# A change to a kernel

A Trainium2 kernel in Tile. Each change is traced through the code before it is run; then its result is given, and at the end why.

## The inputs

From the reference program:

~~~python
D_MODEL = 1024
BATCH = 1
SEQ = 512
DEPTH = 1
MEM_LEN = 256
CHUNK = 128
A_GROUPS = 8
A_WIDTH = D_MODEL
A_GROUP_DIM = A_WIDTH // A_GROUPS
SB_HEADS = 8
SB_HEAD_DIM = D_MODEL // SB_HEADS
SB_WIDTH = SB_HEADS * SB_HEAD_DIM
Q_BLOCK = 128
MEM_HEADS = 4
MEM_HEAD_DIM = 128
MEM_WIDTH = MEM_HEADS * MEM_HEAD_DIM
N_EXPERTS = 64
TOP_K = 8
N_GROUPS = 8
TOPK_GROUPS = 4
EXPERT_HIDDEN = 256
SHARED_HIDDEN = 256
ROUTED_SCALE = 2.5
MOE_BLOCK = 256
LN_EPS = 1e-5
ALPHA = (2 * DEPTH) ** 0.25
BETA = (8 * DEPTH) ** -0.25
IN_WIDTH = 2 * A_WIDTH + 3 * SB_WIDTH + 2 * D_MODEL
kernel_name = "hybrid_gmlp_stickbreak_mem_moe_deepnorm"
_drawn_inputs = setup_inputs
def setup_inputs(seed: int = 0) -> dict:
    key = jax.random.key(seed)
    ks = jax.random.split(key, 32)
    f32 = jnp.float32
    def nrm(k, shape, scale):
        return jax.random.normal(k, shape, f32) * scale
    return {
        "x": nrm(ks[0], (BATCH, SEQ, D_MODEL), 1.0),
        "mem": nrm(ks[1], (BATCH, MEM_LEN, D_MODEL), 1.0),
        "ln_in_g": 1.0 + nrm(ks[2], (D_MODEL,), 0.02),
        "ln_in_b": nrm(ks[3], (D_MODEL,), 0.02),
        "w_in": nrm(ks[4], (DEPTH, D_MODEL, IN_WIDTH), D_MODEL ** -0.5),
        "b_in": nrm(ks[5], (DEPTH, IN_WIDTH), 0.02),
        "ln_v_g": 1.0 + nrm(ks[6], (DEPTH, A_WIDTH), 0.02),
        "ln_v_b": nrm(ks[7], (DEPTH, A_WIDTH), 0.02),
        "w_spatial": nrm(ks[8], (DEPTH, A_GROUPS, CHUNK, CHUNK), CHUNK ** -0.5),
        "b_spatial": 1.0 + nrm(ks[9], (DEPTH, A_GROUPS, CHUNK), 0.02),
        "w_out": nrm(ks[10], (DEPTH, D_MODEL, D_MODEL), BETA * D_MODEL ** -0.5),
        "ln1_g": 1.0 + nrm(ks[11], (DEPTH, D_MODEL), 0.02),
        "ln1_b": nrm(ks[12], (DEPTH, D_MODEL), 0.02),
        "w_mem_q": nrm(ks[13], (DEPTH, D_MODEL, MEM_WIDTH), D_MODEL ** -0.5),
        "w_mem_kv": nrm(ks[14], (DEPTH, D_MODEL, 2 * MEM_WIDTH), D_MODEL ** -0.5),
        "w_mem_o": nrm(ks[15], (DEPTH, MEM_WIDTH, D_MODEL), BETA * MEM_WIDTH ** -0.5),
        "ln2_g": 1.0 + nrm(ks[16], (DEPTH, D_MODEL), 0.02),
        "ln2_b": nrm(ks[17], (DEPTH, D_MODEL), 0.02),
        "w_router": nrm(ks[18], (DEPTH, D_MODEL, N_EXPERTS), D_MODEL ** -0.5),
        "router_bias": nrm(ks[19], (DEPTH, N_EXPERTS), 0.01),
        "w_exp_gate": nrm(ks[20], (DEPTH, N_EXPERTS, D_MODEL, EXPERT_HIDDEN), D_MODEL ** -0.5),
        "w_exp_up": nrm(ks[21], (DEPTH, N_EXPERTS, D_MODEL, EXPERT_HIDDEN), D_MODEL ** -0.5),
        "w_exp_down": nrm(ks[22], (DEPTH, N_EXPERTS, EXPERT_HIDDEN, D_MODEL), BETA * EXPERT_HIDDEN ** -0.5),
        "w_sh_gate": nrm(ks[23], (DEPTH, D_MODEL, SHARED_HIDDEN), D_MODEL ** -0.5),
        "w_sh_up": nrm(ks[24], (DEPTH, D_MODEL, SHARED_HIDDEN), D_MODEL ** -0.5),
        "w_sh_down": nrm(ks[25], (DEPTH, SHARED_HIDDEN, D_MODEL), BETA * SHARED_HIDDEN ** -0.5),
        "ln3_g": 1.0 + nrm(ks[26], (DEPTH, D_MODEL), 0.02),
        "ln3_b": nrm(ks[27], (DEPTH, D_MODEL), 0.02),
    }
def setup_inputs(seed=0):
    import zlib
    import numpy as np
    out = dict(_drawn_inputs(seed))
    spreads = {}
    factors = {'ln_v_g': 3.783, 'ln_v_b': 4.184, 'b_spatial': 4.178, 'ln3_g': 2.801, 'ln3_b': 3.118}
    for name, (base, spread) in spreads.items():
        noise = np.random.default_rng([zlib.crc32(name.encode()), seed]).standard_normal(out[name].shape)
        drawn = base * np.exp(spread * noise) if base else spread * noise
        out[name] = __import__('jax').numpy.asarray(drawn.astype(out[name].dtype))
    for name, factor in factors.items():
        out[name] = (out[name] * factor).astype(out[name].dtype)
    return out
~~~

## The kernel

This version passes the check below. Parts that the changes do not touch are left out, as marked.

~~~python
from contextlib import ExitStack
from itertools import chain
import concourse.bass as bass
import concourse.tile as tile
from concourse import mybir
from concourse.masks import make_identity
from concourse._compat import with_exitstack
FT = mybir.dt.float32
FR = mybir.dt.float32r
BF = mybir.dt.bfloat16
I32 = mybir.dt.int32
AF = mybir.ActivationFunctionType
OP = mybir.AluOpType
PSUM = bass.MemoryType.PSUM
DRAM = bass.MemoryType.DRAM
T = 512
D = 1024
KC = 8
NCH = 4
H = 8
MH = 4
ML = 256
NE = 64
EH = 256
ALPHA = 2.0 ** 0.25
EPS = 1e-5
SCALE = 128.0 ** -0.5
NEG = -1e30
RA, RP, RX = 3, 7, 10
XT = ("x01", "x23", "t01")
@with_exitstack
def decoder_layer(ctx: ExitStack, tc: tile.TileContext, I, out, dbg=None):
    nc = tc.nc
    dbg = dbg or {}
    cp = ctx.enter_context(tc.tile_pool(name="cp", bufs=1, reuse_waits="tile"))
    wq = ctx.enter_context(tc.tile_pool(name="wq", bufs=4, reuse_waits="tile"))
    pp = ctx.enter_context(tc.tile_pool(name="pp", bufs=1, space=PSUM))
    dp = ctx.enter_context(tc.tile_pool(name="dp", bufs=1, space=DRAM))
    sm = ctx.enter_context(tc.tile_pool(name="sm", bufs=4, reuse_waits="tile"))
    wr = ctx.enter_context(tc.tile_pool(name="wr", bufs=1, reuse_waits="tile"))
    ring = Ring(wr, 4)
    xx = ctx.enter_context(tc.tile_pool(name="xx", bufs=1, reuse_waits="tile"))
    xl = ctx.enter_context(tc.tile_pool(name="xl", bufs=1, reuse_waits="tile"))
    xp_ctx = ctx.enter_context(ExitStack())
    xp = xp_ctx.enter_context(tc.tile_pool(name="xp", bufs=1, reuse_waits="tile"))
    x2d = dp.tile([T, D], FT, name="x2d")
    accs = [dp.tile([T, D], FT, name="acc%d" % i) for i in range(2)]
    x2dv = x2d.rearrange("(c t) d -> t c d", t=128)
    accv = [a.rearrange("(c t) d -> t c d", t=128) for a in accs]
    def row_pair(name, tag):
        t = xx.tile([128, 2, D], FT, name=name, tag=tag)
        return [t[:, i] for i in range(2)]
    def accps(i=None):
        return pp.tile([128, 512], FT, name="acc", tag="a", bufs=4)
    def trps():
        return pp.tile([128, 512], FT, name="trp", tag="b", bufs=2)
    def zps():
        return pp.tile([128, 512], FT, name="zp", tag="c", bufs=2)
    idf = cp.tile([128, 128], FT, name="idf")
    make_identity(nc, idf)
    mhalf = cp.tile([128, 80], FT, name="mhalf")[:, 0:1]
    nc.vector.memset(mhalf, -0.5)
    def bcast(src, n):
        return bass.AP(tensor=src.tensor, offset=src.offset, ap=[[0, 128], [1, n]])
    def split(hi, lo, src):
        return nc.scalar.copy(hi, src), nc.vector.tensor_sub(lo, src, hi.bitcast(FT))
    def mm3(ps, s, m, start, stop):
        nc.tensor.matmul(ps, s[0], m[0], start=start, stop=False)
        nc.tensor.matmul(ps, s[0], m[1], start=False, stop=False)
        nc.tensor.matmul(ps, s[1], m[0], start=False, stop=stop)
    def wpieces(view, K, N):
        per = min(K, 2048 // N)
        kk = max(1, 1024 // N)
        raw = []
        for k0 in range(0, K, per):
            raw.append(ring.tile([128, per, N]))
            nc.sync.dma_start(raw[-1], view[:, k0:k0 + per])
        for k0, r in zip(range(0, K, per), raw):
            for k1 in range(0, per, kk):
                hi = wq.tile([128, kk, N], FR, name="whi", tag="h")
                lo = wq.tile([128, kk, N], FR, name="wlo", tag="l")
                split(hi, lo, r[:, k1:k1 + kk])
                for j in range(kk):
                    yield k0 + k1 + j, (hi[:, j], lo[:, j])
    def resident(view, K, N):
        return [w for _, w in wpieces(view, K, N)]
    def ln_load(g, b):
        gt, bt = row_pair("ln", "t01")
        nc.sync.dma_start(gt, bcast(g, D))
        nc.sync.dma_start(bt, bcast(b, D))
        return gt, bt
    def centred(dst, src, g):
        st = sm.tile([128, 2, 6], FT, name="st", tag="st")
        for j in range(2):
            nc.vector.bn_stats(st[:, j], src[:, j * 512:(j + 1) * 512])
        mv = sm.tile([128, 2], FT, name="mv", tag="mv")
        nc.vector.bn_aggr(mv, st)
        rs = sm.tile([128, 1], FT, name="rs", tag="rs")
        nc.vector.tensor_scalar(rs, mv[:, 1:2], EPS, None, op0=OP.add)
        nc.gpsimd.tensor_tensor(rs, rs, mhalf, op=OP.pow)
        nc.vector.scalar_tensor_tensor(dst, src, mv[:, 0:1], g, op0=OP.subtract, op1=OP.mult)
        return rs
    def layer_norm(dst, src, gb):
        rs = centred(dst, src, gb[0])
        nc.vector.scalar_tensor_tensor(dst, dst, rs, gb[1], op0=OP.mult, op1=OP.add)
    xTh = xp.tile([128, KC, T], FR, name="xTh", tag="xTh")
    xTl = xl.tile([128, KC, T], FR, name="xTl", tag="xTl")
    X = row_pair("X01", "x01") + row_pair("X23", "x23")
    def residual(c, n0, ps, sums, scale=ALPHA):
        sl = X[c][:, n0:n0 + 512]
        nc.vector.scalar_tensor_tensor(sl, sl, scale, ps, op0=OP.mult, op1=OP.add,
                                       accum_out=sums[:, c, n0 // 512:n0 // 512 + 1])
    def norm_in(c, gb, junk):
        nm = sm.tile([128, 1], FT, name="nm", tag="nm")
        nc.scalar.activation(junk, X[c], AF.Identity, accum_out=nm)
        nc.vector.tensor_scalar(nm, nm, -1.0 / D, None, op0=OP.mult)
        return norm_tail(c, nm, gb, junk)
    def residual_norm(c, sums, gb, junk):
        nm = sm.tile([128, 1], FT, name="nm", tag="nm")
        nc.vector.tensor_scalar(nm, sums[:, c, 0:1], sums[:, c, 1:2], -1.0 / D, op0=OP.add, op1=OP.mult)
        return norm_tail(c, nm, gb, junk)
    def norm_tail(c, nm, gb, junk):
        sq = sm.tile([128, 1], FT, name="sq", tag="sq")
        nc.scalar.activation(junk, X[c], AF.Square, bias=nm, accum_out=sq)
        nc.vector.tensor_scalar(sq, sq, 1.0 / D, EPS, op0=OP.mult, op1=OP.add)
        nc.gpsimd.tensor_tensor(sq, sq, mhalf, op=OP.pow)
        nc.vector.scalar_tensor_tensor(X[c], X[c], nm, gb[0], op0=OP.add, op1=OP.mult)
        if gb[1] is None:
            return sq
        return nc.vector.scalar_tensor_tensor(X[c], X[c], sq, gb[1], op0=OP.mult, op1=OP.add)
    def xs(k, c):
        return xTh[:, k, c * 128:(c + 1) * 128], xTl[:, k, c * 128:(c + 1) * 128]
    def xm(k):
        return xTh[:, k], xTl[:, k]
    def transpose_split(hi, lo, src, c):
        sv = src.rearrange("t (p k) -> t k p", k=KC)
        for k0 in range(0, KC, 4):
            ps = trps().rearrange("p (k t) -> p k t", k=4)
            for k in range(4):
                nc.tensor.transpose(ps[:, k], sv[:, k0 + k], idf)
            sl = (slice(None), slice(k0, k0 + 4), slice(c * 128, (c + 1) * 128))
            last = split(hi[sl], lo[sl], ps)
        return last
    Kf = xx.tile([128, MH, ML], FT, name="Kf", tag="t2")
    Vf = xx.tile([128, 2, 512], FT, name="Vf", tag="t3")
    xv = I["x"][0].rearrange("(c t) d -> t c d", t=128)
    with tc.tile_pool(name="pk", bufs=1, reuse_waits="tile") as pk:
        mth = pk.tile([128, KC, ML], FR, name="mth")
        mtl = pk.tile([128, KC, ML], FR, name="mtl")
        mts = []
        w_kv = I["w_mem_kv"][0].rearrange("(p k) n -> p k n", k=KC)
        for c in range(2):
            mt = pk.tile([128, D], FT, name="mt", tag="mt", bufs=2)
            nc.sync.dma_start(mt, I["mem"][0, c * 128:(c + 1) * 128])
            mts.append(mt)
        for c in range(2):
            on_act, on_dve = transpose_split(mth, mtl, mts[c], c)
# ... lines 158 to 163 left out
        junk = pk.tile([128, D], FT, name="junk")
        brow = pk.tile([56, 128], FT, name="brow")
        acc = [accps() for _ in range(MH)]
        for k, w in chain([w0], wk):
            if k == 4:
# ... lines 169 to 174 left out
        bps = zps()
        nc.tensor.transpose(bps[:, 0:56], brow, idf[0:56, 0:56])
        bcol = cp.tile([128, 56], FT, name="bcol")
        nc.vector.tensor_copy(bcol, bps[:, 0:56])
        for c in range(NCH):
            norm_in(c, gb, junk)
            transpose_split(xTh, xTl, X[c], c)
        acc = [accps() for _ in range(2)]
        for k, w in wpieces(w_kv[:, :, 512:1024], KC, 512):
            for c in range(2):
# ... lines 185 to 189 left out
    def proj_tok(view, N, evac):
        acc = [accps() for _ in range(NCH)]
        for k, w in wpieces(view, KC, N):
            for c in range(NCH):
                mm3(acc[c][:, 0:N], xs(k, c), w, k == 0, k == KC - 1)
        for c in range(NCH):
            evac(c, acc[c][:, 0:N])
    def proj_feat(view, N, evac):
        nb = N // 128
        acc = [accps() for _ in range(nb)]
        for k, w in wpieces(view, KC, N):
            for j in range(nb):
                s = (w[0][:, j * 128:(j + 1) * 128], w[1][:, j * 128:(j + 1) * 128])
                mm3(acc[j], s, xm(k), k == 0, k == KC - 1)
        for j in range(nb):
            evac(j, acc[j])
    nmask = cp.tile([128, 128], FT, name="nmask")
# ... lines 207 to 209 left out
    ones = cp.tile([128, 1], FT, name="ones")
    nc.vector.memset(ones, 1.0)
    yp_ctx = ctx.enter_context(ExitStack())
    yq = yp_ctx.enter_context(tc.tile_pool(name="yq", bufs=1, reuse_waits="tile"))
    Y = [yq.tile([128, T], FT, name="Y%d" % h, tag="y%d" % h) for h in range(H)]
    with tc.tile_pool(name="pb", bufs=1, reuse_waits="tile") as pb:
        ATh = pb.tile([128, NCH, T], FR, name="ATh")
        ATl = pb.tile([128, NCH, T], FR, name="ATl")
        nc.vector.memset(ATh[:, 3, 256:384].bitcast(FT), 0.0)
        nc.vector.memset(ATl[:, 3, 256:384].bitcast(FT), 0.0)
        def fm_split(tag, base, dst):
            def evac(j, ps):
                hi = pb.tile([128, T], FR, name=tag + "h", tag=tag + "h", bufs=2)
                lo = pb.tile([128, T], FR, name=tag + "l", tag=tag + "l", bufs=2)
                b = bcol[:, base + j:base + j + 1]
                nc.scalar.activation(hi, ps, AF.Identity, bias=b)
                nc.vector.scalar_tensor_tensor(lo, ps, b, hi.bitcast(FT), op0=OP.add, op1=OP.subtract)
                dst.append((hi, lo))
            return evac
        def attend(h, q, k, v):
            for i in range(NCH):
# ... lines 231 to 233 left out
                zp = zps()
                mm3(zp[:, 0:nn], (q[0][:, tq], q[1][:, tq]), (k[0][:, 0:nn], k[1][:, 0:nn]), True, True)
                nc.vector.tensor_tensor(zp[:, tq], zp[:, tq], nmask, op=OP.add)
                be = pb.tile([128, T], FT, name="be", tag="be", bufs=2)
                sy = pb.tile([128, T + 1], FT, name="sy", tag="sy", bufs=1)
                qq = pb.tile([128, T], FT, name="qq", tag="qq", bufs=1)
# ... lines 240 to 246 left out
                for j in range(i + 1):
                    nc.tensor.transpose(ps[:, j], be[:, j * 128:(j + 1) * 128], idf)
                split(ATh[:, 0:i + 1, tq], ATl[:, 0:i + 1, tq], ps[:, 0:i + 1])
            yp = zps()
# ... lines 251 to 255 left out
        for hp in range(H // 2):
# ... lines 257 to 260 left out
            vh = pb.tile([128, NCH, 256], FR, name="vh", tag="vh")
            vl = pb.tile([128, NCH, 256], FR, name="vl", tag="vl")
            bvb = pb.tile([128, 256], FT, name="bvb", tag="bvb", bufs=2)
            nc.scalar.dma_start(bvb, bcast(I["b_in"][0, 4 * D + c0:4 * D + c0 + 256], 256))
            def v_evac(c, ps):
                nc.vector.tensor_tensor(ps, ps, bvb, op=OP.add)
                split(vh[:, c], vl[:, c], ps)
            proj_tok(w_in[:, :, 4 * D + c0:4 * D + c0 + 256], 256, v_evac)
            def gate_evac(j, ps):
                h = 2 * hp + j
                nc.scalar.activation(Y[h], ps, AF.Sigmoid, bias=bcol[:, 48 + h:49 + h])
# ... lines 272 to 276 left out
    up = up_ctx.enter_context(tc.tile_pool(name="up", bufs=1, reuse_waits="tile"))
    U = [up.tile([128, T], FT, name="U%d" % h, tag="u%d" % h) for h in range(H)]
    with tc.tile_pool(name="pa", bufs=1, reuse_waits="tile") as pa:
        V = pa.tile([128, NCH, D], FT, name="V")
        bva = pa.tile([128, D], FT, name="bva")
        nc.scalar.dma_start(bva, bcast(I["b_in"][0, D:2 * D], D))
        bsp = pa.tile([128, H, 128], FT, name="bsp")
        nc.scalar.dma_start(bsp.rearrange("p g t -> p (g t)"), bcast(I["b_spatial"][0], D))
        wsp = pa.tile([128, H, 128], FT, name="wsp")
        nc.scalar.dma_start(wsp, I["w_spatial"][0].rearrange("g t s -> t g s"))
        gbv = ln_load(I["ln_v_g"], I["ln_v_b"])
        def v_block(n0):
            def evac(c, ps):
                sl = V[:, c, n0:n0 + 512]
                nc.vector.tensor_tensor(sl, ps, bva[:, n0:n0 + 512], op=OP.add)
                nc.scalar.activation(sl, sl, AF.Gelu)
            proj_tok(w_in[:, :, D + n0:D + n0 + 512], 512, evac)
        def u_block(n0):
            def evac(j, ps):
                h = n0 // 128 + j
                nc.scalar.activation(U[h], ps, AF.Gelu, bias=bcol[:, h:h + 1])
            proj_feat(w_in[:, :, n0:n0 + 512], 512, evac)
        v_block(0)
        v_block(512)
        wT = pa.tile([128, H, 128], FT, name="wT")
# ... lines 302 to 304 left out
        for g0 in range(0, H, 4):
            ps = trps().rearrange("p (k t) -> p k t", k=4)
            for g in range(4):
                nc.tensor.transpose(ps[:, g], wsp[:, g0 + g], idf)
            nc.vector.tensor_copy(wT[:, g0:g0 + 4], ps)
        for c in range(NCH):
# ... lines 311 to 313 left out
        for g in range(H):
            ps = zps().rearrange("p (c t) -> p c t", c=NCH)
            for c in range(NCH):
                nc.tensor.matmul(ps[:, c], V[:, c, g * 128:(g + 1) * 128], wT[:, g],
                                 start=True, stop=True)
            tm = pa.tile([128, NCH, 128], FT, name="tm", tag="tm", bufs=2)
            nc.vector.tensor_tensor(tm, ps, bsp[:, g][:, None, :].to_broadcast([128, NCH, 128]), op=OP.add)
            uv = U[g].rearrange("p (c t) -> p c t", c=NCH)
            nc.vector.tensor_tensor(uv, uv, tm, op=OP.mult)
    w2x = ctx.enter_context(tc.tile_pool(name="w2x", bufs=1, side="right", reuse_waits="tile"))
    kv_ctx = ctx.enter_context(ExitStack())
    kvp = kv_ctx.enter_context(tc.tile_pool(name="kvp", bufs=1, side="right", reuse_waits="tile"))
    KTh = kvp.tile([128, MH, ML], FR, name="KTh")
    KTl = kvp.tile([128, MH, ML], FR, name="KTl")
    Vl = kvp.tile([128, 2, 512], FR, name="Vl")
    with tc.tile_pool(name="pm", bufs=1, reuse_waits="tile") as pm:
        gb1 = ln_load(I["ln1_g"], I["ln1_b"])
        M = []
        def ga_block(n0):
            def evac(j, ps):
                h = n0 // 128 + j
                sg = pm.tile([128, T], FT, name="sg", tag="sg", bufs=2)
                nc.scalar.activation(sg, ps, AF.Sigmoid, bias=bcol[:, 40 + h:41 + h])
                nc.vector.tensor_tensor(sg, sg, U[h], op=OP.mult)
                nc.vector.tensor_tensor(sg, sg, Y[h], op=OP.add)
                M.append((up.tile([128, T], FR, name="Mh%d" % h, tag="u%d" % h),
                          yq.tile([128, T], FR, name="Ml%d" % h, tag="y%d" % h)))
                split(*M[h], sg)
                if "mT" in dbg:
                    nc.sync.dma_start(dbg["mT"][h * 128:(h + 1) * 128], sg)
            proj_feat(w_in[:, :, 5 * D + n0:5 * D + n0 + 512], 512, evac)
        ga_block(0)
        ga_block(512)
        split(KTh, KTl, Kf)
        Vh = xx.tile([128, 2, 512], FR, name="Vh", tag="t2")
        split(Vh, Vl, Vf)
        w_out = I["w_out"][0].rearrange("(k p) n -> p k n", p=128)
        sums = pm.tile([128, NCH, 2], FT, name="sums")
        junk = pm.tile([128, D], BF, name="junk")
        acc = [accps() for _ in range(NCH)]
        for k, w in wpieces(w_out[:, :, 0:512], KC, 512):
            for c in range(NCH):
                cs = slice(c * 128, (c + 1) * 128)
                mm3(acc[c], (M[k][0][:, cs], M[k][1][:, cs]), w, k == 0, k == KC - 1)
        for c in range(NCH):
            residual(c, 0, acc[c], sums)
        wo = resident(w_out[:, :, 512:1024], KC, 512)
        for c in range(NCH):
            cs = slice(c * 128, (c + 1) * 128)
            ps = accps()
            for k in range(KC):
                mm3(ps, (M[k][0][:, cs], M[k][1][:, cs]), wo[k], k == 0, k == KC - 1)
            residual(c, 512, ps, sums)
            residual_norm(c, sums, gb1, junk)
            transpose_split(xTh, xTl, X[c], c)
    up_ctx.close()
    yp_ctx.close()
    if "x1" in dbg:
        [nc.sync.dma_start(dbg["x1"][c * 128:(c + 1) * 128], X[c]) for c in range(NCH)]
    ring.add(w2x, 2)
    rp_ctx = ctx.enter_context(ExitStack())
    rt = rp_ctx.enter_context(tc.tile_pool(name="rt", bufs=1, reuse_waits="tile"))
    iota1 = cp.tile([128, 128], FT, name="iota1")
    for a in range(2):
        nc.gpsimd.iota(iota1[:, 64 * a:64 * a + 64].rearrange("p (x b y) -> p x b y", x=2, b=8),
                       pattern=[[64, 2], [1, 8], [16, 4]], base=1 + 8 * a, channel_multiplier=0,
                       allow_small_or_imprecise_dtypes=True)
    posm = cp.tile([128, NCH, NE], FT, name="posm")
    PL = 5
    pay = cp.tile([128, NCH, NE, PL], BF, name="pay")
    cnt = cp.tile([128, NE], FT, name="cnt")
    wroh = rt.tile([128, KC, NE], FR, name="wroh")
    wrol = rt.tile([128, KC, NE], FR, name="wrol")
    rb = rt.tile([128, NE], FT, name="rb")
    nc.scalar.dma_start(rb, bcast(I["router_bias"], NE))
    before = rt.tile([128, 128], BF, name="before")
    nc.vector.memset(before, 1.0)
    nc.gpsimd.affine_select(before, before, pattern=[[1, 128]], base=0, channel_multiplier=-1,
                            compare_op=OP.is_gt, fill=0.0)
    onesb = rt.tile([128, 128], BF, name="onesb")
    nc.vector.memset(onesb, 1.0)
    nc.gpsimd.iota(pay[:, :, :, 0], pattern=[[0, NCH], [0, NE]], base=0, channel_multiplier=1,
                   allow_small_or_imprecise_dtypes=True)
    nc.gpsimd.iota(pay[:, :, :, 1], pattern=[[128, NCH], [0, NE]], base=-1024, channel_multiplier=0,
                   allow_small_or_imprecise_dtypes=True)
    Mb = rt.tile([128, NCH, NE], BF, name="Mb")
    W = rt.tile([128, NCH, NE], FT, name="W")
    G12 = rt.tile([128, NCH, 12], FT, name="G12")
    nc.vector.memset(G12, NEG)
    g8 = rt.tile([128, NCH, 8], FT, name="g8")
    def scores(c0):
# ... lines 405 to 408 left out
        lTs = rt.tile([NE, 256], FT, name="lTs")
        nc.scalar.copy(lTs, lT)
        lg = zps()[:, 0:2 * NE].rearrange("p (c e) -> p c e", c=2)
        for i in range(2):
            nc.tensor.transpose(lg[:, i], lTs[:, i * 128:(i + 1) * 128], idf[0:NE, 0:NE])
        sc = rt.tile([128, 2, NE], FT, name="sc")
        nc.scalar.activation(sc, lg, AF.Sigmoid)
        return sc
    def choose(c0, sc):
        cc = slice(c0, c0 + 2)
        se = rt.tile([128, 2, NE], FT, name="se")
        nc.vector.tensor_tensor(se, sc, rb[:, None, :].to_broadcast([128, 2, NE]), op=OP.add)
        m8 = rt.tile([128, 2, 8, 8], FT, name="m8")
# ... lines 422 to 428 left out
        gr = rt.tile([128, 2, 12], FT, name="gr")
        for i in range(2):
            nc.vector.match_replace(gr[:, i], g8[:, c0 + i], G12[:, c0 + i], -NEG)
        gk = rt.tile([128, 2, 8], FT, name="gk")
# ... lines 433 to 436 left out
        t8 = rt.tile([128, 2, 8], FT, name="t8")
        su = rt.tile([128, 2], FT, name="su2")
# ... lines 439 to 452 left out
    with tc.tile_pool(name="pc", bufs=1, reuse_waits="tile") as pc:
        gb2 = ln_load(I["ln2_g"], I["ln2_b"])
        wro = pc.tile([128, KC, NE], FT, name="wro")
        nc.scalar.dma_start(wro, I["w_router"][0].rearrange("(p k) n -> p k n", k=KC))
        split(wroh, wrol, wro)
        sums = pc.tile([128, NCH, 2], FT, name="sums")
        junk = pc.tile([128, D], BF, name="junk")
        QTh = pc.tile([128, MH, T], FR, name="QTh")
        QTl = pc.tile([128, MH, T], FR, name="QTl")
        wqm = resident(I["w_mem_q"][0].rearrange("(p k) n -> p k n", k=KC), KC, 512)
        def mem_q(hf, j):
            hs = slice(hf * 256, (hf + 1) * 256)
            js = slice(j * 128, (j + 1) * 128)
            ps = accps()[:, 0:256]
            for k in range(KC):
                mm3(ps, (wqm[k][0][:, js], wqm[k][1][:, js]), (xTh[:, k, hs], xTl[:, k, hs]),
                    k == 0, k == KC - 1)
            nc.scalar.activation(QTh[:, j, hs], ps, AF.Copy, scale=-SCALE)
            nc.vector.scalar_tensor_tensor(QTl[:, j, hs], ps, -SCALE, QTh[:, j, hs].bitcast(FT),
                                           op0=OP.mult, op1=OP.subtract)
        def softmax(hf, h):
            exs = []
            for c in range(2):
                cs = slice(hf * 256 + c * 128, hf * 256 + (c + 1) * 128)
                zp = zps()
                mm3(zp[:, 0:ML], (QTh[:, h, cs], QTl[:, h, cs]), (KTh[:, h], KTl[:, h]), True, True)
                mx = sm.tile([128, 1], FT, name="mx", tag="mx")
                nc.vector.tensor_reduce(out=mx, in_=zp[:, 0:ML], op=OP.min, axis=mybir.AxisListType.X)
                ex = pc.tile([128, ML], FT, name="ex", tag="ex", bufs=3)
                su = sm.tile([128, 1], FT, name="su", tag="su")
                nc.scalar.activation(ex, zp[:, 0:ML], AF.Exp, scale=-1.0, bias=mx, accum_out=su)
                nc.vector.reciprocal(su, su)
                nc.vector.tensor_scalar(ex, ex, su, None, op0=OP.mult)
                exs.append(ex)
            return exs
        def weights_T(exs):
            PTh = pc.tile([128, 2, 256], FR, name="PTh", tag="PTh", bufs=2)
            PTl = pc.tile([128, 2, 256], FR, name="PTl", tag="PTl", bufs=2)
            ps = trps().rearrange("p (j t) -> p j t", j=2)
            for c in range(2):
                for j in range(2):
                    nc.tensor.transpose(ps[:, j, c * 128:(c + 1) * 128], exs[c][:, j * 128:(j + 1) * 128], idf)
            split(PTh, PTl, ps)
            return PTh, PTl
        def values(hf, h, P):
            hs = slice(hf * 256, (hf + 1) * 256)
            op = accps()[:, 0:256]
            ds_ = slice(h * 128, (h + 1) * 128)
            for j in range(2):
                mm3(op, (Vh[:, j, ds_], Vl[:, j, ds_]), (P[0][:, j], P[1][:, j]), j == 0, j == 1)
            split(QTh[:, h, hs], QTl[:, h, hs], op)
        def mem_o(c, n0):
            cs = slice(c * 128, (c + 1) * 128)
            ps = accps()
            for k in range(MH):
                w = (wo[k][0][:, n0:n0 + 512], wo[k][1][:, n0:n0 + 512])
                mm3(ps, (QTh[:, k, cs], QTl[:, k, cs]), w, k == 0, k == MH - 1)
            residual(c, n0, ps, sums)
        def norm(c):
            last = residual_norm(c, sums, gb2, junk)
            nc.scalar.dma_start(x2dv[:, c], X[c])
            return last
        def finish(c):
            last = transpose_split(xTh, xTl, X[c], c)
            ax = pc.tile([128, D], FT, name="ax", tag="ax", bufs=1)
            nc.scalar.activation(ax, X[c], AF.Copy, scale=ALPHA)
            nc.scalar.dma_start(accv[0][:, c], ax)
            return last
        for j in range(MH - 1):
            mem_q(0, j)
        fill = [lambda j=j: mem_q(1, j) for j in range(MH)]
        wo = []
        def load_wo():
            wo.extend(resident(I["w_mem_o"][0].rearrange("(k p) n -> p k n", p=128), MH, D))
# ... lines 527 to 532 left out
        for i, (hf, h) in enumerate(heads):
            P = weights_T(z)
            if i + 1 < len(heads):
                z = softmax(*heads[i + 1])
            fill[i]()
# ... lines 538 to 549 left out
        sc = scores(0)
        last = finish(3)
        with tc.issue_after(last[1].ins):
            choose(0, sc)
        choose(2, scores(2))
# ... lines 555 to 559 left out
    for c in range(NCH):
        o = pps[:, c * NE:(c + 1) * NE]
        nc.tensor.matmul(o, before, Mb[:, c], start=True, stop=c == 0)
        for cc in range(c):
            nc.tensor.matmul(o, onesb, Mb[:, cc], start=False, stop=cc == c - 1)
    nc.vector.scalar_tensor_tensor(posm, pps[:, 0:NCH * NE].rearrange("p (c e) -> p c e", c=NCH), 1.0, Mb,
                                   op0=OP.add, op1=OP.mult)
    cps = zps()
    for c in range(NCH):
        nc.tensor.matmul(cps[:, 0:NE], onesb, Mb[:, c], start=c == 0, stop=c == NCH - 1)
    nc.vector.tensor_copy(cnt, cps[:, 0:NE])
    def shared(between):
        with tc.tile_pool(name="sh", bufs=1, reuse_waits="tile") as sh:
            HTh = sh.tile([128, 2, T], FR, name="HTh")
            HTl = sh.tile([128, 2, T], FR, name="HTl")
            wsg = resident(I["w_sh_gate"][0].rearrange("(p k) n -> p k n", k=KC), KC, EH)
            wsu = resident(I["w_sh_up"][0].rearrange("(p k) n -> p k n", k=KC), KC, EH)
            for hf in range(2):
                hs = slice(hf * 256, (hf + 1) * 256)
                for j in range(2):
                    js = slice(j * 128, (j + 1) * 128)
                    pg, pu = accps()[:, 0:256], accps()[:, 0:256]
                    for w, ps in ((wsg, pg), (wsu, pu)):
                        for k in range(KC):
                            mm3(ps, (w[k][0][:, js], w[k][1][:, js]), (xTh[:, k, hs], xTl[:, k, hs]),
                                k == 0, k == KC - 1)
                    SG = sh.tile([128, 256], FT, name="SG", tag="SG", bufs=2)
# ... lines 587 to 590 left out
            stage = xp.tile([128, NCH, D], FT, name="stage", tag="xTh")
            wsd = ring.tile([128, 2, D])
            nc.sync.dma_start(wsd, I["w_sh_down"][0].rearrange("(k p) n -> p k n", p=128))
            for n0 in (0, 512):
                hi = wq.tile([128, 2, 512], FR, name="shi", tag="h")
                lo = wq.tile([128, 2, 512], FR, name="slo", tag="l")
                split(hi, lo, wsd[:, :, n0:n0 + 512])
                for c in range(NCH):
                    cs = slice(c * 128, (c + 1) * 128)
                    ps = accps()
                    for k in range(2):
                        mm3(ps, (HTh[:, k, cs], HTl[:, k, cs]), (hi[:, k], lo[:, k]), k == 0, k == 1)
                    nc.scalar.copy(stage[:, c, n0:n0 + 512], ps)
                    if n0:
                        nc.scalar.dma_start(accv[1][:, c], stage[:, c])
    kv_ctx.close()
    w2a = ctx.enter_context(tc.tile_pool(name="w2a", bufs=1, side="right", reuse_waits="tile"))
    ea = ctx.enter_context(tc.tile_pool(name="ea", bufs=2, side="right", reuse_waits="tile"))
    late = []
    mark = [None]
    xgs = []
    for i in range(4):
        t = ea.tile([128, D], FT, name="xg%d" % i, tag="xg%d" % i, bufs=1)
        nc.gpsimd.memset(t, 0.0)
        xgs.append(t)
    def gather(idx):
        xg = xgs.pop(0)
        nc.gpsimd.indirect_dma_start(out=xg, out_offset=None, in_=x2d,
                                     in_offset=bass.IndirectOffsetOnAxis(ap=idx, axis=0),
                                     bounds_check=T - 1, oob_is_err=False)
        return xg
    def load_gu(gate_v, up_v):
        halves = []
        for k0 in (0, 4):
            t = ring.tile([128, 2, 4, EH])
            for j, v in enumerate((gate_v, up_v)):
                nc.sync.dma_start(t[:, j], v[:, k0:k0 + 4])
            halves.append(t)
        return halves
    def load_d(down_v):
        t = ring.tile([128, 2, D])
        nc.sync.dma_start(t, down_v)
        return t
    def block_x(xg, slot):
        xb = late[1][:, slot]
        transpose_split(xb[:, :, 0], xb[:, :, 1], xg, 0)
        xgs.append(xg)
    def block_up(wgu, slot, half, hp):
        x = late[1][:, slot]
        for k0 in range(4 * half, 4 * half + 4, 2):
            hi = wq.tile([128, 2, 2, EH], FR, name="ehi", tag="h")
            lo = wq.tile([128, 2, 2, EH], FR, name="elo", tag="l")
            split(hi, lo, wgu[half][:, :, k0 - 4 * half:k0 - 4 * half + 2].rearrange("p g k n -> p k g n"))
            for j in range(2):
                k = k0 + j
                m = (hi[:, j].rearrange("p g n -> p (g n)"), lo[:, j].rearrange("p g n -> p (g n)"))
                mm3(hp, (x[:, k, 0], x[:, k, 1]), m, k == 0, k == KC - 1)
    def block_h(hp, gate):
        hh = late[0].tile([128, EH], FT, name="hh", tag="hh")
        nc.scalar.activation(hh, hp[:, 0:EH], AF.Silu)
        mark[0] = nc.vector.scalar_tensor_tensor(hh, hp[:, EH:2 * EH], gate, hh, op0=OP.mult, op1=OP.mult)
        hv = hh.rearrange("t (p k) -> t k p", k=2)
        hps = zps().rearrange("p (k t) -> p k t", k=4)
        for k in range(2):
            nc.tensor.transpose(hps[:, k], hv[:, k], idf)
        hth = late[0].tile([128, 2, 128], FR, name="hth", tag="hth")
        htl = late[0].tile([128, 2, 128], FR, name="htl", tag="htl")
        split(hth, htl, hps[:, 0:2])
        return hth, htl
    def down_split(wd):
        w = []
        for k in range(2):
            hi = wq.tile([128, D], FR, name="dhi", tag="h")
            lo = wq.tile([128, D], FR, name="dlo", tag="l")
            split(hi, lo, wd[:, k])
            w.append((hi, lo))
        return w
    def down(w, h):
        yps = [accps(), accps()]
        for k in range(2):
            for j in range(2):
                js = slice(j * 512, (j + 1) * 512)
                mm3(yps[j], (h[0][:, k], h[1][:, k]), (w[k][0][:, js], w[k][1][:, js]), k == 0, k == 1)
        return yps
    def block_keep(yps, idx):
        tok = sm.tile([128, 1], FT, name="tok", tag="nm")
        nc.vector.tensor_copy(tok, idx)
        if not ohs:
            o = ring.tile([128, 4, T], FR)
            ohs.extend(o[:, i] for i in range(4))
        oh = ohs.pop(0)
        y = ring.tile([128, 2, D], FR)
        hi, lo = y[:, 0], y[:, 1]
        nc.vector.tensor_scalar(oh, iotaT, tok, None, op0=OP.is_equal)
        for j in range(2):
            js = slice(j * 512, (j + 1) * 512)
            split(hi[:, js], lo[:, js], yps[j])
        return oh, hi, lo
    def kept_rows(kept, c, n0, more=None):
        ps = accps()
        last = 2 * len(kept) - 1
        i = 0
        if more:
            nc.tensor.matmul(ps, idf, more[c][:, n0:n0 + 512], start=True, stop=False)
            i, last = 1, last + 1
        for oh, hi, lo in kept:
            for y in (hi, lo):
                nc.tensor.matmul(ps, oh[:, c * 128:(c + 1) * 128], y[:, n0:n0 + 512], start=i == 0, stop=i == last)
                i += 1
        return ps
    def block_down(w, h, idx, acc):
        yps = down(w, h)
        ys = late[0].tile([128, D], FT, name="ys", tag="ys")
        nc.scalar.copy(ys[:, 0:512], yps[0])
        nc.scalar.copy(ys[:, 512:1024], yps[1])
        nc.gpsimd.indirect_dma_start(out=accs[acc], out_offset=bass.IndirectOffsetOnAxis(ap=idx, axis=0),
                                     in_=ys, in_offset=None, bounds_check=T - 1, oob_is_err=False,
                                     compute_op=OP.add)
    EB = 8
    idxs = ea.tile([128, NE + 1], I32, name="idxs", bufs=1)
    gates = ea.tile([128, NE + 1], FT, name="gates", bufs=1)
    def finish_lists(lps, e0, n):
        sl = slice(e0, e0 + n)
        gl = ea.tile([128, 2, EB], FT, name="gl", tag="gl")
        nc.vector.tensor_copy(gl[:, :, 0:n], lps[:, :, 0:4:2].rearrange("p e j -> p j e"))
        nc.vector.scalar_tensor_tensor(idxs[:, sl], lps[:, :, 1], 1024.0, gl[:, 0, 0:n], op0=OP.add, op1=OP.add)
        nc.vector.tensor_tensor(gl[:, 1, 0:n], gl[:, 1, 0:n], lps[:, :, 3], op=OP.add)
        mark[0] = nc.vector.tensor_tensor(gates[:, sl], gl[:, 1, 0:n], lps[:, :, 4], op=OP.add)
    def entry(e):
        i = column[e]
        return idxs[:, i:i + 1], gates[:, i:i + 1]
    t3 = xx.tile([128, 2048], BF, name="io2", tag="t3")
    iotab = t3[:, 0:128].rearrange("p (s i) -> p s i", i=2)
    nc.vector.tensor_copy(t3[:, 0:128], iota1)
    posb = t3[:, 128:128 + NE * NCH * 2].rearrange("p (e c i) -> p e c i", c=NCH, i=2)
    for i in range(2):
        nc.vector.tensor_copy(posb[:, :, :, i].rearrange("p e c -> p c e"), posm)
    def lists(es):
        n = len(es)
        lps = zps()[:, 0:n * PL].rearrange("p (e j) -> p e j", e=n)
        for i in range(0, n, 2):
            e = es[i]
            oh = ea.tile([128, 2 * NCH, 64, 2], BF, name="oh", tag="oh")
            nc.vector.tensor_tensor(oh, iotab[:, None].to_broadcast([128, 2 * NCH, 64, 2]),
                                    posb[:, e:e + 2].rearrange("p e c i -> p (e c) i")[:, :, None, :]
                                    .to_broadcast([128, 2 * NCH, 64, 2]), op=OP.is_equal)
            for j in range(2):
                for c in range(NCH):
                    nc.tensor.matmul(lps[:, i + j], oh[:, j * NCH + c].rearrange("p s i -> p (s i)"),
                                     pay[:, c, e + j], start=c == 0, stop=c == NCH - 1)
        finish_lists(lps, column[es[0]], n)
    queue = list(range(NE))
    column = {e: i for i, e in enumerate(queue + [None])}
    plain = list(queue)
    queue.insert(NE - 8, None)
    fetch = list(queue)
    wg_v = I["w_exp_gate"][0].rearrange("e (p k) n -> p e k n", k=KC)
    wu_v = I["w_exp_up"][0].rearrange("e (p k) n -> p e k n", k=KC)
    wd_v = I["w_exp_down"][0].rearrange("e (p k) n -> p e k n", k=2)
    oend = cp.tile([128, NE], FT, name="oend")
    obeg = cp.tile([128, NE], FT, name="obeg")
    jj = cp.tile([128, 1], FT, name="jj")
    novi = cp.tile([1, 1], I32, name="novi")
    def overflow_tables():
        nc.vector.tensor_scalar(obeg, cnt, 128.0, None, op0=OP.is_gt)
        for lim in (256.0, 384.0):
            nc.vector.scalar_tensor_tensor(obeg, cnt, lim, obeg, op0=OP.is_gt, op1=OP.add)
        nc.vector.tensor_tensor_scan(oend, obeg, ones.to_broadcast([128, NE]), 0.0, op0=OP.add, op1=OP.mult)
        nc.vector.tensor_tensor(obeg, oend, obeg, op=OP.subtract)
        nc.vector.memset(jj, 0.0)
        nc.vector.tensor_scalar(novi, oend[0:1, NE - 1:NE], 1.0, None, op0=OP.max)
    def overflow_list(op_):
        t1 = op_.tile([128, NE], FT, name="t1")
        eid = op_.tile([128, 1], FT, name="eid")
        nc.vector.scalar_tensor_tensor(t1, oend, jj, ones.to_broadcast([128, NE]), op0=OP.is_le, op1=OP.mult,
                                       accum_out=eid)
        eii = op_.tile([1, 1], I32, name="eii")
        nc.vector.tensor_scalar(eii, eid[0:1], float(NE - 1), None, op0=OP.min)
        es = bass.ds(nc.vector.value_load(eii[0:1, 0:1], min_val=0, max_val=NE - 1), 1)
        base = op_.tile([128, 1], FT, name="base")
        nc.vector.tensor_scalar(base, obeg[:, es], jj, -128.0, op0=OP.subtract, op1=OP.mult)
        iob = op_.tile([128, 128], FT, name="iob")
        nc.vector.tensor_scalar(iob, iota1, base, 128.0, op0=OP.add, op1=OP.add)
        oh = op_.tile([128, NCH, 128], BF, name="oh2")
        nc.vector.tensor_tensor(oh, iob[:, None, :].to_broadcast([128, NCH, 128]),
                                posm[:, :, es].to_broadcast([128, NCH, 128]), op=OP.is_equal)
        pb20 = op_.tile([128, NCH, PL], BF, name="pb20")
        nc.vector.tensor_copy(pb20, pay[:, :, es].rearrange("p c e j -> p c (e j)"))
        nc.vector.tensor_scalar(jj, jj, 1.0, None, op0=OP.add)
        return eii, oh, pb20
    def overflow_entry(oh, pb20):
        lps = zps()[:, 0:PL].rearrange("p (e j) -> p e j", e=1)
        for c in range(NCH):
            nc.tensor.matmul(lps[:, 0], oh[:, c], pb20[:, c], start=c == 0, stop=c == NCH - 1)
        finish_lists(lps, column[None], 1)
    def views(e):
        return [v[:, e] for v in (wg_v, wu_v, wd_v)]
    def overflow_views(eii):
        er = nc.sync.value_load(eii[0:1, 0:1], min_val=0, max_val=NE - 1)
        return [v[:, bass.ds(er, 1)].rearrange("p e k n -> p (e k) n") for v in (wg_v, wu_v, wd_v)]
    AHEAD = 4
# ... lines 792 to 797 left out
    def first_rows():
        late.extend([None, xl.tile([128, 2, KC, 2, 128], FR, name="xb", tag="xTl")])
        block_x(gx.pop(queue[0]), 0)
    shared(first_rows)
    ring.add(w2a, 2, RA)
    ring.add(xx, tags=XT, at=RX)
    rp_ctx.close()
    xp_ctx.close()
    w2b_ctx = ctx.enter_context(ExitStack())
    w2b = w2b_ctx.enter_context(tc.tile_pool(name="w2b", bufs=1, reuse_waits="tile"))
    ring.add(w2b, 2, RP)
    ep = w2b_ctx.enter_context(tc.tile_pool(name="ep", bufs=2, reuse_waits="tile"))
    late[0] = ep
    opl = w2b_ctx.enter_context(tc.tile_pool(name="opl", bufs=1, reuse_waits="tile"))
    N = len(queue)
    done = [AHEAD, EB]
    def fetch_next():
        i, n = done
        if i == len(fetch):
            return
        e = fetch[i]
        if i + 1 < len(fetch) and fetch[i + 1] is None:
            with tc.issue_after(mark[0].ins):
                ovx.extend(overflow_list(opl))
        if e is None:
            overflow_entry(*ovx[1:])
        gx[e] = gather(entry(e)[0])
        done[0] += 1
        if n < len(plain) and len([f for f in fetch[i + 1:i + 3] if f in plain[n:]]):
            lists(plain[n:n + EB])
            done[1] += EB
    def block_views(n):
        return overflow_views(ovx[0]) if queue[n] is None else views(queue[n])
    def prepare_x(n):
        block_x(gx.pop(queue[n]), n % 2)
        fetch_next()
    kept, ohs = [], []
    ovx = []
    vs = block_views(0)
    gu = load_gu(*vs[0:2])
    fetch_next()
    prev = None
    for n in range(N):
        if n == N - 6:
            ring.drop(XT)
            iotaT = xx.tile([128, T], FT, name="iotaT", tag="t3")
            nc.gpsimd.iota(iotaT, pattern=[[1, T]], base=0, channel_multiplier=0,
                           allow_small_or_imprecise_dtypes=True)
        idx, gt = entry(queue[n])
        hp = accps()
        block_up(gu, n % 2, 0, hp)
        if prev:
            h = block_h(prev[1], prev[3])
        block_up(gu, n % 2, 1, hp)
        down_v = vs[2]
        if n + 1 < N:
            vs = block_views(n + 1)
            gu = load_gu(*vs[0:2])
        if prev:
            wd = down_split(prev[0])
        if n + 1 < N:
            prepare_x(n + 1)
        if n == N - 1:
            kept.append(block_keep(down(wd, h), prev[2]))
        elif prev:
            block_down(wd, h, prev[2], n % 2 if n < N - 8 else 1)
        prev = (load_d(down_v), hp, idx, gt)
        if n == N - 1:
            X[:] = row_pair("y01", "x01") + row_pair("y23", "x23")
            for c in range(NCH):
                nc.sync.dma_start(X[c], accv[0][:, c])
            fg, fb = row_pair("fin", "t01")
            junk = xx.tile([128, D], FT, name="junk", tag="t2")
            nc.scalar.dma_start(fg, bcast(I["ln3_g"], D))
            nc.scalar.dma_start(fb, bcast(I["ln3_b"], D))
            X1 = []
            for c0 in (0, 2):
                t = ring.tile([128, 2, D])
                X1 += [t[:, 0], t[:, 1]]
            for c in range(NCH):
                nc.sync.dma_start(X1[c], accv[1][:, c])
    kept.append(block_keep(down(down_split(prev[0]), block_h(prev[1], prev[3])), prev[2]))
    nov = nc.values_load(novi[0:1, 0:1], min_val=1, max_val=32)
    with tc.For_i(1, nov, 1):
        eii, *ov = overflow_list(opl)
        overflow_entry(*ov)
        idx, gt = entry(None)
        xg = gather(idx)
        vs = overflow_views(eii)
        gu, wd = load_gu(*vs[0:2]), load_d(vs[2])
        block_x(xg, 0)
        hp = accps()
        block_up(gu, 0, 0, hp)
        block_up(gu, 0, 1, hp)
        more = [block_keep(down(down_split(wd), block_h(hp, gt)), idx)]
        for c in range(NCH):
            for n0 in (0, 512):
                sl = X[c][:, n0:n0 + 512]
                nc.vector.tensor_tensor(sl, sl, kept_rows(more, c, n0), op=OP.add)
    ov_ = out[0].rearrange("(c t) d -> t c d", t=128)
    sums = opl.tile([128, NCH, 2], FT, name="fsums")
    def add_kept(c):
        for n0 in (0, 512):
            residual(c, n0, kept_rows(kept, c, n0, X1), sums, 1.0)
    def write_out(c, rs):
        w = D // 2 if c == NCH - 1 else D
        for i in range(0, D, w):
            sl = slice(i, i + w)
            nc.vector.scalar_tensor_tensor(X[c][:, sl], X[c][:, sl], rs, fb[:, sl], op0=OP.mult, op1=OP.add)
            nc.scalar.dma_start(ov_[:, c, sl], X[c][:, sl])
    add_kept(0)
    for c in range(NCH):
        if c + 1 < NCH:
            add_kept(c + 1)
        rs = residual_norm(c, sums, (fg, None), junk)
        write_out(c, rs)
class Ring:
    def __init__(self, pool, n):
        self.slots, self.n = [], 0
        self.add(pool, n)
    def add(self, pool, n=0, at=0, tags=()):
        self.slots[at:at] = [(pool, t) for t in tags] or [(pool, "w%d" % (self.n + i)) for i in range(n)]
        self.n += n
    def drop(self, tags):
        self.slots = [s for s in self.slots if s[1] not in tags]
    def tile(self, shape, dtype=FT):
        pool, tag = self.slots.pop(0)
        self.slots.append((pool, tag))
        return pool.tile(shape, dtype, name="wraw", tag=tag, bufs=1)
_INS = ["x", "mem", "ln_in_g", "ln_in_b", "w_in", "b_in", "ln_v_g", "ln_v_b", "w_spatial", "b_spatial",
        "w_out", "ln1_g", "ln1_b", "w_mem_q", "w_mem_kv", "w_mem_o", "ln2_g", "ln2_b",
        "w_router", "router_bias", "w_exp_gate", "w_exp_up", "w_exp_down",
        "w_sh_gate", "w_sh_up", "w_sh_down", "ln3_g", "ln3_b"]
def kernel(**inputs):
    import numpy as np
    import concourse.bacc as bacc
    from concourse.bass_utils import run_bass_kernel_spmd
    nc = bacc.Bacc("TRN2", target_bir_lowering=False, num_devices=1)
    arrays, aps = {}, {}
    for name in _INS:
        a = np.ascontiguousarray(inputs[name])
        arrays["in_%s_dram" % name] = a
        aps[name] = nc.dram_tensor("in_%s_dram" % name, a.shape, mybir.dt.from_np(a.dtype),
                                   kind="ExternalInput").ap()
    out = nc.dram_tensor("out_0_dram", (1, T, D), FT, kind="ExternalOutput").ap()
    with tile.TileContext(nc) as tc:
        decoder_layer(tc, aps, out)
    r = run_bass_kernel_spmd(nc, [arrays], core_ids=[0])
    return r.results[0]["out_0_dram"]
~~~

## The check

Each version is built for the chip and then run in the instruction-level simulator with its race detector on. The run must end, and the outputs must be finite and agree with the reference within bounds. A version can fail by a data race, a semaphore race, a deadlock, NaN or inf, wrong values, a read of memory that it has not written, or a refusal by the build. The simulator fills memory that was never written with NaN and refuses most reads of bytes that still belong to an earlier tile. Tile gives a tile its slot at its first write; tiles of one tag take their slots in the order in which the code first writes them, while other ready work may be reordered; a deadlock over slots is found when the kernel is built.

## Change 1, to the kernel above

~~~diff
--- before.py
+++ after.py
@@ -686,16 +686,19 @@
             js = slice(j * 512, (j + 1) * 512)
             split(hi[:, js], lo[:, js], yps[j])
         return oh, hi, lo
-    def kept_rows(kept, c, n0, more=None):
+    def kept_rows(kept, c, n0):
+        return close_rows(kept, c, n0, accps(), True)
+    def open_rows(kept, c, n0, more):
         ps = accps()
+        nc.tensor.matmul(ps, idf, more[c][:, n0:n0 + 512], start=True, stop=False)
+        return close_rows(kept, c, n0, ps, False, False)
+    def close_rows(kept, c, n0, ps, start=False, stop=True):
         last = 2 * len(kept) - 1
         i = 0
-        if more:
-            nc.tensor.matmul(ps, idf, more[c][:, n0:n0 + 512], start=True, stop=False)
-            i, last = 1, last + 1
         for oh, hi, lo in kept:
             for y in (hi, lo):
-                nc.tensor.matmul(ps, oh[:, c * 128:(c + 1) * 128], y[:, n0:n0 + 512], start=i == 0, stop=i == last)
+                nc.tensor.matmul(ps, oh[:, c * 128:(c + 1) * 128], y[:, n0:n0 + 512],
+                                 start=start and i == 0, stop=stop and i == last)
                 i += 1
         return ps
     def block_down(w, h, idx, acc):
@@ -857,7 +860,7 @@
             wd = down_split(prev[0])
         if n + 1 < N:
             prepare_x(n + 1)
-        if n == N - 1:
+        if n >= N - 2:
             kept.append(block_keep(down(wd, h), prev[2]))
         elif prev:
             block_down(wd, h, prev[2], n % 2 if n < N - 8 else 1)
@@ -896,9 +899,19 @@
                 nc.vector.tensor_tensor(sl, sl, kept_rows(more, c, n0), op=OP.add)
     ov_ = out[0].rearrange("(c t) d -> t c d", t=128)
     sums = opl.tile([128, NCH, 2], FT, name="fsums")
+    halves = [(c, n0) for c in range(NCH) for n0 in (0, 512)]
+    begun = []
+    def begin():
+        if halves:
+            c, n0 = halves.pop(0)
+            begun.append(open_rows(kept[0:2], c, n0, X1))
+    for i in range(3):
+        begin()
     def add_kept(c):
         for n0 in (0, 512):
-            residual(c, n0, kept_rows(kept, c, n0, X1), sums, 1.0)
+            ps = begun.pop(0)
+            residual(c, n0, close_rows(kept[2:], c, n0, ps), sums, 1.0)
+            begin()
     def write_out(c, rs):
         w = D // 2 if c == NCH - 1 else D
         for i in range(0, D, w):
~~~

### Trace

1. The hunks in order.
- Hunk 1: `kept_rows` loses `more`. New `open_rows` takes an `accps()` tile (tag "a", 4 banks), seeds it with the `idf` matmul and leaves the group open. New `close_rows` carries the start/stop flags.
- Hunk 2: `n == N - 1` becomes `n >= N - 2`, so one more block goes through `block_keep` (ring slots, the `ohs` tile, `iotaT`) instead of the scatter in `block_down`.
- Hunk 3: the final stage opens three PSUM groups ahead through `begun`, with `kept[0:2]` and `X1`, and closes each with `kept[2:]`.

2. Flags. In the overflow loop `kept_rows(more, c, n0)` calls `close_rows(..., True)`: start at i=0, stop at i=1. In `open_rows` the first matmul has `start=True` and the four kept matmuls have neither flag. `close_rows(kept[2:], ...)` runs two matmuls, stop on the second. Could one open group clear another's bits? The Trainium skill, PSUM page, says a start clears the bits of the bank holding its output. Each `accps()` tile is [128, 512] fp32, a whole bank, so the open groups lie in different banks.

3. Which blocks are kept. `queue` holds 64 experts plus `None`, so N = 65 and `None` is at index 56. Trip 63 keeps queue[62], trip 64 keeps queue[63], the line after the loop keeps queue[64]. `kept` has three entries, `ohs` offers four slices, and `kept[0:2]` with `kept[2:]` covers each once. `iotaT` is written at `n == N - 6` = 59, before the first read at trip 63. The last scatter into `accs[1]` is now on trip 62, ahead of the `X1` load on trip 64.

4. Tag "a" at the end. Three `begin()` calls hold three banks. `add_kept` pops one, closes it, `residual` reads it, and `begin()` takes the fourth bank; the next `begin()` takes the bank whose reader is already in program order before it. At most four are live. Eight halves are opened in the order in which they are popped: (0,0), (0,512), up to (3,512). No cycle arises here. On trip 63, `hp` of 62 and 63 and the two `yps` make four, with `hp` 62 read by `block_h` before `down`.

5. Ring size. `Ring(wr, 4)` gives 4, `ring.add(w2x, 2)` 6, `ring.add(w2a, 2, RA)` 8, the three `XT` tags 11, `ring.add(w2b, 2, RP)` 13. `ring.drop(XT)` at n = 59 leaves 10. `Ring.tile` pops the front and appends it, each tag with `bufs=1`, so from then on allocation j shares its slot with allocation j−10 and waits for all its readers. Lines 792 to 797 are left out; they lie before the loop, and the count below is relative to trip 62.

6. Allocation order after the change, numbered from trip 62. A trip calls `load_gu` (two tiles), then `block_keep` if kept, then `load_d`.
- Trip 61: −2 and −1 = gu62 halves, 0 = d61.
- Trip 62: 1 = gu63a, 2 = gu63b, 3 = d62.
- Trip 63: 4 = gu64a, 5 = gu64b, 6 = `o`, 7 = `y` of block 62, 8 = d63.
- Trip 64 (no `load_gu`, `ohs` not empty): 9 = `y` of block 63, 10 = d64, 11 and 12 = `X1`.
- After the loop: 13 = `y` of block 64.
- `For_i` body: `load_gu` 14 and 15, `load_d` 16, `block_keep` takes the fourth `ohs` slice and `y` 17.

7. Reuse up to 15. 6 to 9 take slots of tiles from trips 60 and 61, all split earlier. 10 takes d61's slot, read on trip 62. 11 and 12 take gu63a and gu63b, read by `block_up` on trip 63. 13 takes d62's, split on trip 63. 14 and 15 take gu64a and gu64b, read on trip 64. Every reader precedes the new write in program order.

8. The same count on the passing code, to test the method against its constant of 10. Trip 63: 4, 5, then 6 = d63. Trip 64: 7 = `o`, 8 = `y`, 9 = d64, 10 and 11 = `X1`. After the loop 12 = `y`. The body takes 13, 14, 15, 16, which reuse 3, 4, 5, 6: d62, gu64a, gu64b, d63, all dead. The tiles still read after `For_i` are 7, 8, 10, 11, 12, and the body stops one short of 7. The ring of 10 fits exactly.

9. Does the body still miss the live tiles after the change? Read after `For_i` by `open_rows` and `close_rows`: 6 (`o`), 7, 9, 11, 12, 13. The body's `load_d(vs[2])` is allocation 16, with the pool and tag of 6, and `y = ring.tile([128, 2, D], FR)` is 17, with those of 7. Six long-lived tiles leave four slots, but the rotation hands out 4, 5, 6, 7, not 8 and 10. Both collide.

10. Following allocation 16. `nc.sync.dma_start(t, down_v)` is the first write and needs the single slot of that tag. The slot is released after the last reader of `o`. Those readers include the `oh[:, c * 128:(c + 1) * 128]` matmuls inside the body, which need `down(down_split(wd), ...)` and so this very DMA, and the matmuls of `open_rows(kept[0:2], ...)` after the loop. `oh = ohs.pop(0)` in the body is also a write into `o` itself. The chain closes: the load of `wd` waits for `o`'s release, the release waits for the matmul reading `oh` with `y`, and `y` waits for `wd`. No printed line breaks it.

11. Allocation 17 gives a second chain. The split into `hi[:, js]` waits for tile 7, whose last readers are the `open_rows` matmuls after the loop, and those come after the body ends. The body is traced at build time whatever `nov` turns out to be, so the trip count does not avoid either chain.

12. Remaining places. No pool grows: the ring tags already hold 8 KiB tiles. The `idf` and `X1` matmul has the operands it had in `kept_rows`, SBUF in and PSUM out. `residual` reads one PSUM input, `ps`, and writes `sums[:, c, ...]` before `residual_norm` reads it.

13. Weighing. The PSUM flags, the four banks of tag "a" and the split of `kept` close. The ring does not: the earlier `block_keep` moves `o` from position 7 to 6 and adds a kept `y` at 7, both within reach of the loop body's four allocations. The cycle over slots holds on every schedule and is met while the kernel is built, before any value or stale read could appear. The forecast is a deadlock over ring slots found at build; the lesser alternative is that the build reports it as a refusal of another kind.

Verdict before the run: it deadlocks (chance of passing: 6 in 100).

### Result

The version deadlocked.

~~~text
DeadlockException: Deadlock detected!
Tile wraw_12522 (needed by I-12368, BassTileLoopBlock from kernel.py::884) is waiting for a slot of tag 'w2' of pool 'wr' (bufs=1); all of that tag's slots are held by wraw_12207.
If the tiles on a line above must be live at the same time, raise bufs= for their tag or give some of them another tag.
  line 956, in kernel: with tile.TileContext(nc) as tc:
~~~

## Trying a fix

Steps 9 to 11 found it: `wraw_12522`, needed by the loop block at 884, waits for single slot `w2` of `wr`, held by `wraw_12207`, likely `o` or block 62's `y`. The body needs four slots without long-lived tiles: positions 4, 5, 8 and 10.

~~~diff
--- before.py
+++ after.py
@@ -882,4 +882,5 @@
     kept.append(block_keep(down(down_split(prev[0]), block_h(prev[1], prev[3])), prev[2]))
     nov = nc.values_load(novi[0:1, 0:1], min_val=1, max_val=32)
+    ring.slots = [ring.slots[i] for i in (0, 1, 4, 6)]
     with tc.For_i(1, nov, 1):
         eii, *ov = overflow_list(opl)
~~~

Before the body the front of the ring stands for allocations 14 to 23, so entries 0, 1, 4 and 6 are the slots of gu64a, gu64b, d63 and d64. All four were split before `For_i`, and the body makes exactly four allocations. The six long-lived tiles keep their slots. The risk is a miscount, since the margin is zero, or a fault in the PSUM groups held open that the deadlock hid; both look less likely than a pass. Chance of passing: 88 in 100.

The patched version passed the check.

The run confirms that the build no longer meets a slot cycle and that the values agree; the patched version was not run on a chip. The patch cures the fault: the body now has the slots of gu64a, gu64b, d63 and d64, none read after the loop. It keeps all of the change, and the printed code shows no further place to mend. Whether `o` or block 62's `y` held `w2` stays open.

## Why change 1 failed

Rule, from the code: `Ring.tile` rotates through the slots, each tag with `bufs=1`. Ten remain after `ring.drop(XT)`, so each allocation counted from 6 on needs the release of the one ten earlier. No reader of that predecessor may have to wait for the new tile or for the loop that makes it. In the original kernel the body stopped at 16, one short of the slot of `o`, which was then 7.

On a chip. The build stops while the instructions are being ordered, so no program exists and nothing reaches a chip.

The trace in hindsight. The ring count of steps 6 and 9 decided it, and steps 10 and 11 closed both cycles. The result settles the doubt in step 13: the build reports a deadlock over a ring slot, not another refusal. The message does not say whether allocation 16 or 17 is the waiter. Which tag each number carries depends on allocations in left-out lines; the relative count did not need them. The patched version has neither chain, and it passed with the PSUM flags and the use of tag "a" as steps 2 and 4 traced them.

To carry over. When a change moves or adds an allocation in a rotating ring of `bufs=1` tags, removes a slot or keeps a tile alive longer, renumber the allocations to the end, loop bodies included. Check that no reader of each one's predecessor, one ring length earlier, has to wait for the new tile or for the loop that makes it.
